# A change to a kernel

A Trainium2 kernel in raw Bass. Each change is traced through the code before it is run; then its result is given, and at the end why.

## The inputs

From the reference program:

~~~python
D_MODEL = 2048
BATCH = 1
SEQ = 256
DEPTH = 2
N_A_LAYERS = DEPTH // 2
N_B_LAYERS = DEPTH - N_A_LAYERS
RWKV_HEAD = 64
RWKV_HEADS = D_MODEL // RWKV_HEAD
D_DECAY_LORA = max(32, int(round(1.8 * D_MODEL ** 0.5 / 32)) * 32)
D_AAA_LORA = max(32, int(round(1.8 * D_MODEL ** 0.5 / 32)) * 32)
D_GATE_LORA = max(32, int(round(0.6 * D_MODEL ** 0.8 / 32)) * 32)
GN_EPS = 64e-5
MOBA_HEAD_DIM = 128
MOBA_HEADS = D_MODEL // MOBA_HEAD_DIM
MOBA_BLOCK = 256
MOBA_TOPK = 3
MOBA_Q_CHUNK = 32
NEG = -1e30
D_FF = ((8 * D_MODEL // 3 + 255) // 256) * 256
ALPHA = (2 * DEPTH) ** 0.25
BETA = (8 * DEPTH) ** -0.25
LN_EPS = 1e-5
kernel_name = "yoco_rwkv7_moba_deepnorm"
_drawn_inputs = setup_inputs
def setup_inputs(seed: int = 0) -> dict:
    key = jax.random.key(seed)
    ks = iter(jax.random.split(key, 40))
    f32 = jnp.float32
    D, F, H, N = D_MODEL, D_FF, RWKV_HEADS, RWKV_HEAD
    A, Bn = N_A_LAYERS, N_B_LAYERS
    HD = MOBA_HEADS * MOBA_HEAD_DIM
    def dense(shape, fan_in, scale=1.0):
        return jax.random.normal(next(ks), shape, f32) * (scale * fan_in ** -0.5)
    def noise(shape, s):
        return jax.random.normal(next(ks), shape, f32) * s
    ratio = jnp.arange(D, dtype=f32) / (D - 1)
    w0_base = -6.0 + 5.0 * ratio ** 0.85 + 0.5
    return {
        "x": jax.random.normal(next(ks), (BATCH, SEQ, D), f32),
        "a_mix": jax.random.uniform(next(ks), (A, 6, D), f32, 0.1, 0.9),
        "a_w_r": dense((A, D, D), D),
        "a_w_k": dense((A, D, D), D),
        "a_w_v": dense((A, D, D), D),
        "a_w_o": dense((A, D, D), D, BETA),
        "a_w0": w0_base[None, :] + noise((A, D), 0.1),
        "a_w1": dense((A, D, D_DECAY_LORA), D, 0.1),
        "a_w2": dense((A, D_DECAY_LORA, D), D_DECAY_LORA, 0.1),
        "a_a0": noise((A, D), 0.1),
        "a_a1": dense((A, D, D_AAA_LORA), D, 0.1),
        "a_a2": dense((A, D_AAA_LORA, D), D_AAA_LORA, 0.1),
        "a_g1": dense((A, D, D_GATE_LORA), D),
        "a_g2": dense((A, D_GATE_LORA, D), D_GATE_LORA),
        "a_k_k": 0.85 + noise((A, D), 0.02),
        "a_k_a": 1.0 + noise((A, D), 0.02),
        "a_r_k": -0.04 + noise((A, H, N), 0.02),
        "a_lnx_w": 1.0 + noise((A, D), 0.02),
        "a_lnx_b": noise((A, D), 0.02),
        "kv_w_k": dense((D, HD), D),
        "kv_w_v": dense((D, HD), D),
        "b_w_q": dense((Bn, D, HD), D),
        "b_w_o": dense((Bn, HD, D), HD, BETA),
        "ffn_w_gate": dense((DEPTH, D, F), D),
        "ffn_w_up": dense((DEPTH, D, F), D),
        "ffn_w_down": dense((DEPTH, F, D), F, BETA),
        "ln1_w": 1.0 + noise((DEPTH, D), 0.02),
        "ln1_b": noise((DEPTH, D), 0.02),
        "ln2_w": 1.0 + noise((DEPTH, D), 0.02),
        "ln2_b": noise((DEPTH, D), 0.02),
    }
def setup_inputs(seed=0):
    import zlib
    import numpy as np
    out = dict(_drawn_inputs(seed))
    spreads = {}
    factors = {'a_w1': 8.0,
     'a_w2': 8.0,
     'a_a0': 5.771,
     'a_a1': 8.0,
     'a_a2': 8.0,
     'a_k_k': 8.0,
     'a_k_a': 8.0,
     'a_r_k': 7.811,
     'a_lnx_w': 8.0,
     'a_lnx_b': 8.0}
    for name, (base, spread) in spreads.items():
        noise = np.random.default_rng([zlib.crc32(name.encode()), seed]).standard_normal(out[name].shape)
        drawn = base * np.exp(spread * noise) if base else spread * noise
        out[name] = __import__('jax').numpy.asarray(drawn.astype(out[name].dtype))
    for name, factor in factors.items():
        out[name] = (out[name] * factor).astype(out[name].dtype)
    return out
~~~

## The kernel

This version passes the check below. Parts that the changes do not touch are left out, as marked.

~~~python
from contextlib import ExitStack
import numpy as np
import concourse.bass as bass
from concourse import mybir
F32 = mybir.dt.float32
F32R = mybir.dt.float32r
ALU = mybir.AluOpType
ACT = mybir.ActivationFunctionType
AX = mybir.AxisListType
P = 128
D = 2048
T = 256
TT = T // P
KT = D // P
# ... lines 15 to 19 left out
KC = 2
# ... lines 21 to 23 left out
FK = 4
FU = FK * 2
# ... lines 26 to 97 left out
class Count:
    def __init__(self, sem):
        self.sem, self.base, self.n = sem, 0, 0
    def up(self, ins):
        ins.then_inc(self.sem, 1)
# ... lines 103 to 112 left out
def trunk(nc, x, rows, rwkv_rows, lora, w, consts, ln_rows, y):
    with ExitStack() as ctx:
        def sem(name):
            return ctx.enter_context(nc.semaphore(name))
# ... lines 117 to 143 left out
            big = sb("big", [P, 124 * 256], stack=early)
# ... lines 145 to 155 left out
        KB = 256
# ... lines 157 to 163 left out
        KN_ = carve(big, 56 * KB, TT, D)
        A_ = carve(big, 72 * KB, TT, D)
        xT = carve(big, 88 * KB, KT, T + 1)
        V_ = carve(big, 88 * KB, TT, D)
        xxT = carve(big, 104 * KB + KB // 2, KT, T)
        LK = big[:, 16 * KB:96 * KB].rearrange("p (n x) -> p n x", n=2)
        rowsn = carve(big, 121 * KB, P)
        rowsl = carve(big, 122 * KB, P)
        xn = K_
        w1 = carve(big, 56 * KB, KT, LR)
        a1 = carve(big, 62 * KB, KT, LR)
        g1 = carve(big, 40 * KB, KT, LG)
        w2 = carve(big, 0, D)
        a2 = carve(big, 8 * KB, D)
        places = {"a2t": [a2t, 0, 28 * KB], "rec2": [rec2, 0, 8192]}
        def tmp(place, *shape):
            n = int(np.prod(shape))
            p = places[place]
            p[1] += n
            assert p[1] <= p[2], place
            return carve(p[0], p[1] - n, *shape)
        masks = carve(big, 121 * KB, C_CAP - C_TI)
        def mask(at, *shape):
            return carve(masks, at - C_TI, *shape)
        tri_i, ind, eye64 = mask(C_TI, P), mask(C_IND, 2), mask(C_I64, CHUNK)
        mask_lv, mask_ar = mask(C_LM, LEVELS, CHUNK), mask(C_AR, 2 * CHUNK)
        G = [tmp(place, 8 * 4 * CHUNK).rearrange("p (l x t n h c) -> p l x t n h c", l=2, x=2, t=TT, n=2, h=2) for place in ("rec2", "a2t")]
        RI = [tmp(place, 2, 4, 3, CHUNK) for place in ("rec2", "a2t")]
        XT = [tmp(place, 2, 4 * CHUNK) for place in ("rec2", "a2t")]
        X, Z, XS = tmp("rec2", 2, 4 * CHUNK), tmp("rec2", 2, 4 * CHUNK), tmp("rec2", 4 * CHUNK)
        BK = tmp("rec2", 2, 2, TT, P)
        UHW = tmp("a2t", 2, 4, 2, CHUNK)
        MQ = tmp("a2t", 2, 3, P)
        S = tmp("a2t", 2, 3, CHUNK)
        PC = carve(pad_ring, 0, 3, 2, 4)
        y_sq = carve(big, 32 * KB, TT, 2 * P)
        parb, parw = carve(a2t, 28 * KB, 2, 2 * P), carve(a2t, 30 * KB, 2, 2 * P)
        g2p = [tmp("rec2", 2, 2 * P) for _ in range(3)]
        E = carve(big, 36 * KB, 2, TT, 2 * P)
        BH = (A_, K_)
        rk = carve(big, 32 * KB, NB)
        ntmp = carve(big, 36 * KB, TT, NB)
        zf = carve(big, 104 * KB + KB // 2, WHOLE * KC, T)
        rawf = raw[:].rearrange("p s k n -> p s (k n)").rearrange("p s (k n) -> p s k n", k=FK)
        H = carve(common, 0, TT, D)
        Zn = carve(common, 16 * KB, TT, D)
        hF = carve(a2t, KT * T, KT, T)
        gtmp = carve(common, 32 * KB, TT, NB)
        wb = carve(big, 40 * KB, 2, D)
        wb_last = carve(a2t, 0, 2, D)
        Kn = carve(big, 40 * KB, TT, D)
        Vn = carve(big, 56 * KB, TT, D)
        Qn = carve(big, 72 * KB, TT, D)
        okept = carve(big, 88 * KB, KEPT, 2, T)
        QKT = [carve(big, (100 + 4 * n) * KB, 2, 4 * P) for n in range(2)]
        Sm = [carve(big, (108 + 3 * n) * KB, 2, 3 * P) for n in range(2)]
        PT = [carve(big, (114 + 3 * n) * KB, 2, 3 * P) for n in range(2)]
        cap = carve(big, 120 * KB, 3 * P)
        raw_landed = [sem(f"raw_landed{s}") for s in range(RING)]
        hi_done, split_done, chunk_used = sem("hi_done"), sem("split_done"), sem("chunk_used")
        bank_free = [sem("bank_free0"), sem("bank_free1")]
# ... lines 225 to 232 stand in the diff
        dve_step = sem("dve_step")
        masks_in, h0_in, wb_in, cap_in = (sem(n) for n in ("masks_in", "h0_in", "wb_in", "cap_in"))
        cum_made, cum_read, decay_done, nat_done = (sem(n) for n in ("cum_made", "cum_read", "decay_done", "nat_done"))
        ix_set, iz_made, iz_set, ixt_made, ixt_set, first_set, moved = (
            sem(n) for n in ("ix_set", "iz_made", "iz_set", "ixt_made", "ixt_set", "first_set", "moved"))
        y_centred, y_squared = sem("y_centred"), sem("y_squared")
        names = ("tr_made arT_set bkT_set g_made g_set av_made av_set uhw_made uhw_set "
                 "post_made s_made s_set y_made y_set")
        lq = [{n: sem(f"lane{s}_{n}") for n in names.split()} for s in range(2)]
        zz_done, idle_set, y_normed, pool_step = (sem(n) for n in ("zz_done", "idle_set", "y_normed", "pool_step"))
        parb_in, parw_in = ([sem(f"{n}{s}") for s in range(2)] for n in ("parb_in", "parw_in"))
        g2_in = [sem(f"g2_in{s}") for s in range(3)]
        bonus_set, last_z = sem("bonus_set"), sem("last_z")
        npar_in, rk_in, sq_asked, sq_done = (sem(n) for n in ("npar_in", "rk_in", "sq_asked", "sq_done"))
        fill_landed = [sem(f"fill_landed{s}") for s in range(RING)]
        fill_used, fill_copied = sem("fill_used"), sem("fill_copied")
        ix_turned, xt_kept = sem("ix_turned"), sem("xt_kept")
        nk_done = sem("nk_done")
        gate_made, gate_kept = sem("gate_made"), sem("gate_kept")
        z_tr, z_tr_done = sem("z_tr"), sem("z_tr_done")
        zt_kept, zhi_done, w_used = sem("zt_kept"), sem("zhi_done"), sem("w_used")
        tile_done = sem("tile_done")
        xhat_done, ln_tr, ln_aff, ln_hi, h_done = (sem(n) for n in ("xhat_done", "ln_tr", "ln_aff", "ln_hi", "h_done"))
        h_tr, hhi_done, hlo_done = (sem(n) for n in ("h_tr", "hhi_done", "hlo_done"))
        qk_tr, qkt_set, s_made, nm_set, p_set, p_normed, pt_made, pt_set, o_made, o_kept, ohi_set, olo_set, s_read = (
            sem(n) for n in ("qk_tr", "qkt_set", "s_made", "nm_set", "p_set", "p_normed", "pt_made", "pt_set", "o_made", "o_kept", "ohi_set", "olo_set", "s_read"))
        y_out = sem("y_out")
        block = ctx.enter_context(nc.Block())
        @block.sync
        def _(sp):
            def chunk(c, s, src):
                if not isinstance(c, int) or c >= RING:
                    sp.wait_ge(split_done, c - (RING - 1))
                sp.dma_start(raw[:, s], src.rearrange("(k p) n -> p k n", p=P)).then_inc(raw_landed[s], 16)
            def stream(c0, mats, kt, col):
                for n, m in enumerate(mats):
                    for j in range(kt // KC):
                        c = n * (kt // KC) + j
                        chunk(c0 + c, c % RING, m[j * KC * P:(j + 1) * KC * P, col])
            def stream_first(c0, m):
                for ch in range(CJ):
                    if RING <= ch < RING + PLAIN:
                        sp.wait_ge(chunk_used, c0 + ch - RING + 1)
                    chunk(c0 + ch, ch % RING, m[ch * KC * P:(ch + 1) * KC * P, 0:NB])
            def blocks(c0, mats, kt, n, n0=0):
                per = len(mats) * kt // KC
                if per % RING:
                    with sp.Fori(0, n // 2) as i:
                        for b in range(2):
                            for j in range(kt // KC):
                                c = b * (kt // KC) + j
                                chunk(i * (2 * per) + (c0 + c), c % RING,
                                      mats[0][j * KC * P:(j + 1) * KC * P, bass.ds(i * (2 * NB) + (n0 + b) * NB, NB)])
                else:
                    with sp.Fori(0, n) as i:
                        stream(i * per + c0, mats, kt, bass.ds(i * NB + n0 * NB, NB))
            xv = x[0].rearrange("(t p) d -> p t d", p=P)
            for b in range(NJ):
                cs = slice(b * NB, (b + 1) * NB)
                sp.dma_start(xn[:, :, cs], xv[:, :, cs]).then_inc(x_in[b], 16)
            sp.wait_ge(wa1_in[1], 16)
            stream(0, [w["k"]], KT, slice(0, NB))
            for b in range(1, NJ):
                stream(b * CJ, [w["k"]], KT, slice(b * NB, (b + 1) * NB))
            blocks(PH["proj"][0] + NJ * CJ, [w["r"]], KT, NJ)
            blocks(PH["proj"][0] + 2 * NJ * CJ, [w["v"]], KT, SOLID)
            def load_g2(g):
                if g >= 3:
                    sp.wait_ge(gate_made, g - 2)
                sp.dma_start(g2p[g % 3], lora["g2"][:, g * 2 * P:(g + 1) * 2 * P].rearrange("(k p) n -> p k n", p=P)).then_inc(g2_in[g % 3], 16)
            for n in range(LATE * KT // FK):
                if n == RING:
                    sp.wait_ge(chunk_used, PH["wo"][0])
                    for g in range(3):
                        load_g2(g)
                s, ch = n % RING, n % (KT // FK)
                cs = slice((EARLY + n // (KT // FK)) * 2 * P, (EARLY + n // (KT // FK) + 1) * 2 * P)
                if n < RING:
                    sp.wait_ge(split_done, PH["wo"][0] - RING + n + 1)
                else:
                    sp.wait_ge(fill_used, n - RING + 1)
                sp.dma_start(rawf[:, s], w["v"][ch * FK * P:(ch + 1) * FK * P, cs].rearrange("(k p) n -> p k n", p=P)).then_inc(fill_landed[s], 16)
            for g in range(3, GROUPS):
                load_g2(g)
            for g in range(WHOLE):
                sp.wait_ge(fill_used, LATE * KT // FK - RING + g + 1)
                sp.dma_start(raw[:, g], w["o"][g * KC * P:(g + 1) * KC * P, 0:NB].rearrange("(k p) n -> p k n", p=P)).then_inc(fill_landed[g], 16)
            for e, (b, ch) in enumerate(ZOUT):
                if e < RING:
                    sp.wait_ge(w_used, e + 1)
                chunk(PH["wo"][0] + e, e % RING, w["o"][ch * KC * P:(ch + 1) * KC * P, b * NB:(b + 1) * NB])
            blocks(PH["wo"][0] + len(ZOUT), [w["o"]], KT, NJ - 2, 2)
            stream_first(PH["up0"][0], w["gate"][0])
            stream(PH["up0"][0] + CJ, [w["up"][0]], KT, slice(0, NB))
            blocks(PH["up0"][0] + 2 * CJ, [w["gate"][0], w["up"][0]], KT, FB - 1, 1)
            blocks(PH["down0"][0], [w["down"][0]], FT, NJ)
            stream_first(PH["kvq"][0], w["kv_k"])
            blocks(PH["kvq"][0] + CJ, [w["kv_k"]], KT, NJ - 1, 1)
            for n, m in enumerate(("kv_v", "q")):
                blocks(PH["kvq"][0] + (n + 1) * NJ * CJ, [w[m]], KT, NJ)
            for e, (b, ch) in enumerate(OUT):
                chunk(PH["ao"][0] + e, e % RING, w["ao"][ch * KC * P:(ch + 1) * KC * P, b * NB:(b + 1) * NB])
            blocks(PH["ao"][0] + 2 * CJ, [w["ao"]], KT, NJ - 2, 2)
            stream_first(PH["up1"][0], w["gate"][1])
            stream(PH["up1"][0] + CJ, [w["up"][1]], KT, slice(0, NB))
            blocks(PH["up1"][0] + 2 * CJ, [w["gate"][1], w["up"][1]], KT, FB - 1, 1)
            blocks(PH["down1"][0], [w["down"][1]], FT, NJ)
            yv = y[0].rearrange("(t p) d -> p t d", p=P)
            for t in range(TT):
                for b in range(NJ):
                    cs = slice(b * NB, (b + 1) * NB)
                    sp.wait_ge(h_done, 3 * TT + t * NJ + b + 1)
                    sp.dma_start(yv[:, t, cs], H[:, t, cs]).then_inc(y_out, 16)
            sp.wait_ge(y_out, 16 * TT * NJ)
        @block.gpsimd
        def _(pool):
            xv = x[0].rearrange("(t p) d -> p t d", p=P)
            nc.gpsimd.memset(idle[:], 0.0).then_inc(idle_set, 1)
            pool.wait_ge(idle_set, 1)
            def wait_aside(k, ready, value):
                pool.wait_ge(ready, value)
                nc.gpsimd.tensor_tensor(idle[:, k:k + 1], idle[:, 0:1], idle[:, 0:1], ALU.mult)
            nc.gpsimd.dma_start(ident[:], consts[:, C_ID:C_ID + P]).then_inc(id_in, 16)
            nc.gpsimd.dma_start(rowsn[0:6 * KT], rows).then_inc(rows_in, 16)
            nc.gpsimd.dma_start(rowsl, ln_rows.rearrange("a b n (k p) -> (a b n k) p", p=P)).then_inc(rows_in, 16)
            pool.wait_ge(x_in[1], 16)
# ... lines 359 to 364 stand in the diff
                nc.gpsimd.dma_start(dst[LR:LR + 1], lora[bias]).then_inc(wa2_in, 16)
            pool.wait_ge(rows_made, 2)
            nc.gpsimd.dma_start(masks, consts[:, C_TI:C_CAP]).then_inc(masks_in, 16)
            pool.wait_ge(lora1_made, 3)
            nc.gpsimd.dma_start(R_, rwkv_rows[0:2].partition_broadcast(P)).then_inc(npar_in, 16)
            pool.wait_ge(lora2_made, 2 * NJ)
            for n in range(NJ):
                if n:
                    pool.wait_ge(nk_done, n)
                nc.gpsimd.dma_start(rk, rwkv_rows[2, n * NB:(n + 1) * NB].partition_broadcast(P)).then_inc(rk_in, 16)
            def load_row(dst, row, g, landed):
                nc.gpsimd.dma_start(dst[:, g % 2], rwkv_rows[row, g * 2 * P:(g + 1) * 2 * P].partition_broadcast(P)).then_inc(landed[g % 2], 16)
            def load_b(g):
                if g >= 2:
                    pool.wait_ge(bonus_set, g - 1)
                load_row(parb, 4, g, parb_in)
            def load_w(g):
                if g >= 2:
                    pool.wait_ge(zz_done, g - 1)
                load_row(parw, 3, g, parw_in)
            pstep = Count(pool_step)
            def then(k, ins):
                pstep.up(ins)
                wait_aside(k, pool_step, pstep.now())
            def naturals(g):
                cs = slice(g * 2 * P, (g + 1) * 2 * P)
                Pi, Pn, Pe = E[:, 0], E[:, 1], L_[:, :, cs]
                pool.wait_ge(decay_done, g + 1)
                then(5, nc.gpsimd.tensor_tensor(Pe, Pe, Pi, ALU.mult))
                nc.gpsimd.tensor_tensor(KN_[:, :, cs], KN_[:, :, cs], Pe, ALU.mult)
                nc.gpsimd.tensor_tensor(R_[:, :, cs], R_[:, :, cs], Pi, ALU.mult)
                for m in BH:
                    last = nc.gpsimd.tensor_tensor(m[:, :, cs], m[:, :, cs], Pn, ALU.mult)
                last.then_inc(nat_done, 1)
            def across(v):
                return v.unsqueeze(1).broadcast_to([P, TT, 2 * P])
            def bonus(g):
                cs = slice(g * 2 * P, (g + 1) * 2 * P)
                def heads(m):
                    return m[:, :, cs].rearrange("p t (h i) -> p t h i", i=HD)
                pool.wait_ge(lq[0]["uhw_made"], g + 1)
                wait_aside(1, lq[1]["uhw_made"], g + 1)
                pool.wait_ge(parb_in[g % 2], 16 * (g // 2 + 1))
                then(2, nc.gpsimd.tensor_tensor(heads(KN_), heads(V_), bsum[:, :, g * 4:(g + 1) * 4].unsqueeze(3).broadcast_to([P, TT, 4, HD]), ALU.mult))
                nc.gpsimd.tensor_tensor(KN_[:, :, cs], KN_[:, :, cs], across(parb[:, g % 2]), ALU.add).then_inc(bonus_set, 1)
            def finish(g):
                yv, vv, gv = (m[:, :, g * 2 * P:(g + 1) * 2 * P] for m in (R_, KN_, L_))
                pool.wait_ge(parw_in[g % 2], 16 * (g // 2 + 1))
                wait_aside(3, gate_kept, g + 1)
                pool.wait_ge(y_normed, g + 1)
                then(4, nc.gpsimd.tensor_tensor(yv, yv, across(parw[:, g % 2]), ALU.mult))
                then(5, nc.gpsimd.tensor_tensor(yv, yv, vv, ALU.add))
                nc.gpsimd.tensor_tensor(yv, yv, gv, ALU.mult).then_inc(zz_done, 1)
            naturals(0)
            pool.wait_ge(chunk_used, PH["wo"][0])
            for g in range(2):
                load_b(g)
                load_w(g)
            for g in range(1, GROUPS):
                naturals(g)
                if g in (4, 5):
# ... lines 426 to 452 left out
        def half(n):
            return slice(n * CHUNK, (n + 1) * CHUNK)
        @block.tensor
        def _(pe):
            mm, tr = nc.tensor.matmul, nc.tensor.transpose
            def chunk(c, ch, parity, kt, hi, lo):
                s = (ch + (CF * parity if kt == FT else 0)) % RING
                pe.wait_ge(split_done, c + (ch + 1))
                for k2 in range(KC):
                    k = ch * KC + k2
                    for t in range(TT):
                        o, tok = ps[:, 2 * parity + t, :], slice(t * P, (t + 1) * P)
                        mm(o, hi[:, k, tok], whi[:, s, k2, :], start=(k == 0), stop=False)
                        mm(o, hi[:, k, tok], wlo[:, s, k2, :], start=False, stop=False)
                        last = mm(o, lo[:, k, tok], whi[:, s, k2, :], start=False, stop=(k == kt - 1))
                last.then_inc(chunk_used, 1)
            def job(c, u, parity, kt, hi, lo):
                pe.wait_ge(bank_free[parity], u + 1)
                for ch in range(kt // KC):
                    chunk(c, ch, parity, kt, hi, lo)
            def last_job(c, u, kt, hi, lo):
                per = kt // KC
                pe.wait_ge(bank_free[1], u + 1)
                for ch in range(per - RING):
                    chunk(c, ch, 1, kt, hi, lo)
                for t in range(TT):
                    tok = slice(t * P, (t + 1) * P)
                    for ch in range(per - RING, per):
                        s = (ch + (CF if kt == FT else 0)) % RING
                        if t == 0:
                            pe.wait_ge(split_done, c + ch + 1)
                        for k2 in range(KC):
                            k = ch * KC + k2
                            mm(ps[:, 2 + t, :], hi[:, k, tok], whi[:, s, k2, :], start=False, stop=False)
                            mm(ps[:, 2 + t, :], hi[:, k, tok], wlo[:, s, k2, :], start=False, stop=False)
                            last = mm(ps[:, 2 + t, :], lo[:, k, tok], whi[:, s, k2, :], start=False, stop=(k == kt - 1))
                        if t == 1:
                            last.then_inc(chunk_used, 1)
                    if t == 0:
                        last.then_inc(tile_done, 1)
            def last_two(c, j, kt, hi, lo):
                job(c, j // 2, 0, kt, hi, lo)
                last_job(c + kt // KC, j // 2, kt, hi, lo)
            def first_job(c, u, ready, ready0):
                pe.wait_ge(bank_free[0], u + 1)
                for ch in range(CJ):
                    pe.wait_ge(ready, ready0 + ch + 1)
                    chunk(c, ch, 0, KT, ahi, alo)
            def jobs(c0, j0, n, kt, hi, lo):
                per = kt // KC
                with pe.Fori(0, n // 2) as i:
                    for b in range(2):
                        job(i * (2 * per) + (c0 + b * per), i + j0 // 2, b, kt, hi, lo)
            pe.wait_ge(id_in, 16)
            pe.wait_ge(rows_in, 32)
            tr(ps[:, 0, 0:6 * KT], rowsn[0:6 * KT], ident[0:6 * KT, 0:6 * KT]).then_inc(rows_made, 1)
            tr(ps[:, 2, 0:P], rowsl, ident[:]).then_inc(rows_made, 1)
            for g in range(KT // KC):
                pe.wait_ge(x_in[g * KC * P // NB], 16)
                if g >= 4:
                    pe.wait_ge(xt_copied, g - 3)
                for k2 in range(KC):
                    for t in range(TT):
                        k = g * KC + k2
                        last = tr(ps[:, 4 + g % 4, k2 * T + t * P:k2 * T + (t + 1) * P], xn[:, t, k * P:(k + 1) * P], ident[:])
                last.then_inc(xt_made, 1)
            pe.wait_ge(xt_copied, KT // KC)
            for n, (m, buf) in enumerate(((w1, L_), (a1, A_))):
# ... lines 521 to 527 stand in the diff
            mx = L_.rearrange("p t (k n) -> p (t k) n", n=T)
            for k in range(KT):
                pe.wait_ge(lmix_done, 2 * KT + k + 1)
                for m in range(2):
                    last = mm(ps[:, 6 + m, 0:T], g1[:, k, m * P:(m + 1) * P], mx[:, k, :], start=(k == 0), stop=(k == KT - 1))
# ... lines 533 to 540 stand in the diff
                for t in range(TT):
                    last = mm(ps[:, 4 + 2 * (n % 2) + t, :], h[0:LR + 1, t * P:(t + 1) * P],
                              m[0:LR + 1, (n % NJ) * NB:(n % NJ + 1) * NB], start=True, stop=True)
                last.then_inc(lora2_made, 1)
            A_of, B_of = (lambda a: ps[:, 4 + 2 * a]), (lambda a: ps[:, 5 + 2 * a])
            def at(g, a, h):
                return (4 * g + 2 * a + h) * HD
            def columns(g, a, h):
                return slice(at(g, a, h), at(g, a, h) + HD)
            def decays(g):
                cs = slice(g * 2 * P, (g + 1) * 2 * P)
                for a in range(2):
                    if g:
                        pe.wait_ge(lq[a]["av_set"], g)
                mm(ps[:, 4], tri_i, L_[:, :, cs], start=True, stop=True)
                for a in range(2):
                    for t in range(TT):
                        last = mm(ps[:, 6, 4 * a + 2 * t:4 * a + 2 * t + 2], L_[:, t, (2 * g + a) * P:(2 * g + a + 1) * P], ind, start=True, stop=True)
                last.then_inc(cum_made, 1)
            def transposes_of(g):
                for a, q in enumerate(lq):
                    if a == 0:
                        pe.wait_ge(nat_done, g + 1)
                    if g > 1:
                        pe.wait_ge(q["y_set"], g - 1)
                    pairs = slice((2 * g + a) * P, (2 * g + a + 1) * P)
                    arT = A_of(a).rearrange("p (n u t c) -> p n t u c", n=2, u=2, t=TT)
                    bkT = B_of(a).rearrange("p (n t c) -> p n t c", n=2, t=TT)
                    for t in range(TT):
                        tr(arT[:, 0, t], KN_[:, t, pairs], ident[:])
                        tr(arT[:, 1, t], R_[:, t, pairs], ident[:])
                    for n in range(2):
                        for t in range(TT):
                            last = tr(bkT[:, n, t], BH[n][:, t, pairs], ident[:])
                    last.then_inc(q["tr_made"], 1)
            def products(g, a):
                q = lq[a]
                pe.wait_ge(q["arT_set"], g + 1)
                pe.wait_ge(q["bkT_set"], g + 1)
                for x in range(2):
                    for t in range(TT):
                        for u in range(2):
                            for h in range(2):
                                last = mm(ps[half(u), 4 + 2 * a + h, (x * TT + t) * P:(x * TT + t + 1) * P], BK[half(h), a, x, t, half(u)],
                                          RI[g % 2][half(h), a, 2 * u + t, 0:2], start=True, stop=True)
                last.then_inc(q["g_made"], 1)
            def each(place):
                for j in range(4):
                    for u in range(2):
                        last = place(j, j // TT, j % TT, half(u))
                return last
            def value_part(g, a):
                q = lq[a]
                if g >= EARLY:
                    pe.wait_ge(fill_copied, g - EARLY + 1)
                pe.wait_ge(q["g_set"], g + 1)
                each(lambda j, h, t, u: mm(A_of(a)[u, half(j)], G[g % 2][u, a, 1, t, 0, h], V_[u, t, columns(g, a, h)],
                                           start=True, stop=True)).then_inc(q["av_made"], 1)
            def quarters(place):
                for j in range(4):
                    for a in range(2):
# ... lines 602 to 689 left out
            def fill(n):
                for _ in range(n):
# ... lines 692 to 704 left out
                    else:
                        k, t = i // TT, i % TT
                        ch = ((g - EARLY) * KT + k) // FK
# ... lines 708 to 710 left out
                        last = mm(ps[:, 3, t * T:(t + 1) * T], xxT[:, k, t * P:(t + 1) * P], rawf[:, s, k % FK],
# ... lines 712 to 726 left out
            def out_parts(n):
                for _ in range(n):
                    g, k2, t = part[0] // 4, part[0] // 2 % 2, part[0] % 2
                    if part[0] % 4 == 0:
                        pe.wait_ge(fill_landed[g], 16 * (LATE * KT // FK // RING + 1))
# ... lines 732 to 837 left out
            def z_chunk(e):
# ... lines 839 to 843 left out
                for k2 in range(KC):
                    k = ch * KC + k2
                    for t in range(TT):
                        o, tok, s = ps[:, 2 * b + t, :], slice(t * P, (t + 1) * P), e % RING
# ... lines 848 to 856 left out
            def normed_job(n, name):
# ... lines 858 to 866 left out
                def plain(t, ch):
                    tok = slice(t * P, (t + 1) * P)
# ... lines 869 to 920 left out
            def heads_tr(i):
# ... lines 922 to 924 left out
                for h in range(2):
                    hs = slice((2 * i + h) * P, (2 * i + h + 1) * P)
# ... lines 927 to 946 left out
            def heads_out(i):
# ... lines 948 to 953 left out
                for h in range(2):
                    hs = slice((2 * i + h) * P, (2 * i + h + 1) * P)
# ... lines 956 to 958 left out
            def out_chunk(e):
# ... lines 960 to 964 left out
                for k2 in range(KC):
                    k = ch * KC + k2
                    for t in range(TT):
                        o, tok, s = ps[:, 2 * b + t, :], slice(t * P, (t + 1) * P), e % RING
# ... lines 969 to 1008 left out
        def _(act):
# ... lines 1010 to 1017 left out
            act.wait_ge(rows_made, 2)
            nc.scalar.copy(mixT[:], ps[:, 0, 0:6 * KT]).then_inc(bank_free[0], 1)
            nc.scalar.copy(lnT[:], ps[:, 2, 0:P]).then_inc(bank_free[1], 1)
            for g in range(KT // KC):
                act.wait_ge(xt_made, g + 1)
                nc.scalar.copy(xT[:, g * KC:(g + 1) * KC, 1:T + 1], ps[:, 4 + g % 4, :].rearrange("p (k t) -> p k t", k=KC)).then_inc(xt_copied, 1)
            split_hi(0, 0, RING)
            def operand_hi(n, g):
                act.wait_ge(mix_done, n * (KT // KC) + g + 1)
                nc.scalar.copy(ahi[:, g * KC:(g + 1) * KC], xxT[:, g * KC:(g + 1) * KC] if n == 2 else mtmp[:, g % 2]).then_inc(mixhi_done, 1)
            act.wait_ge(lora1_made, 1)
            A(hw[0:LR], ps[0:LR, 4, 0:T], ACT.Tanh).then_inc(lora1_copied, 1)
            act.wait_ge(lora1_made, 2)
            nc.scalar.copy(ha[0:LR], ps[0:LR, 5, 0:T]).then_inc(lora1_copied, 1)
# ... lines 1032 to 1034 left out
            for m in range(2):
                A(hg[:, m], ps[:, 6 + m, 0:T], ACT.Sigmoid).then_inc(lora1_copied, 1)
# ... lines 1037 to 1048 left out
            def decays(g):
# ... lines 1050 to 1057 left out
                cs = slice(g * 2 * P, (g + 1) * 2 * P)
# ... lines 1059 to 1114 left out
            def keep(g):
                act.wait_ge(fill_used, (g - EARLY + 1) * (KT // FK))
# ... lines 1117 to 1195 left out
            def z_hi(g, src):
                k = slice(g * KC, (g + 1) * KC)
# ... lines 1198 to 1237 left out
            def ffn(layer):
# ... lines 1239 to 1259 left out
                hidden_hi(u0 + FB - 1, slice((FB - 1) * 4, FB * 4))
# ... lines 1261 to 1292 left out
                act.wait_ge(chunk_used, min(PH["ao"][0], PH["ao"][0] - CJ + i + 1))
                nc.scalar.copy(ahi[:, 2 * i:2 * i + 2], ps[:, 6:8, 0:T]).then_inc(ohi_set, 1)
            def hand_over(i):
                act.wait_ge(chunk_used, PH["ao"][0] - CJ + i + 1)
                nc.scalar.copy(ahi[:, 2 * i:2 * i + 2], okept[:, i]).then_inc(ohi_set, 1)
            A(nsmall[:, 0:1], rstd[:, 0:1], ACT.Exp)
            split_hi(q0 + RING, 0, CJ)
            keep_q(0)
            for p in range(STEPS):
                ahead = q0 + CJ + 4 * p + RING
                if p == 2 or p == 4 or p == 6:
                    keep_q(p // 2)
                split_hi(ahead, 0, 1)
                if p == 5:
                    hand_over(0)
                split_hi(ahead + 1, 0, 1)
                if p:
                    keep_pt(p - 1)
                if p == 5:
                    hand_over(1)
                split_hi(ahead + 2, 0, 1)
                if p == 5:
                    hand_over(2)
                probs(p)
                split_hi(ahead + 3, 0, 1)
                if p == 5:
                    hand_over(3)
                if p:
                    keep_out(p - 1)
            c = PH["ao"][0] + 8 + RING
            split_hi(c, 0, 2)
            keep_pt(STEPS - 1)
            split_hi(c + 2, 0, 1)
            keep_out(STEPS - 1)
            split_hi(c + 3, 0, NJ * CJ - 8 - RING - 3)
            norm_affine(2, PH["up1"][0])
            ffn(1)
        @block.vector
        def _(dve):
            V = nc.vector
            step = Count(dve_step)
            def then(ins):
                step.up(ins)
                dve.wait_ge(dve_step, step.now())
            def rsqrt_seed(dst, src, t):
                I32 = mybir.dt.int32
                then(V.tensor_scalar(t.bitcast(I32), src.bitcast(I32), 1, None, ALU.logical_shift_right))
                then(V.tensor_scalar(dst.bitcast(I32), t.bitcast(I32), -1.0, float(0x5F3759DF), ALU.mult, ALU.add))
            def newton(dst, src, t):
                then(V.tensor_tensor(t, dst, dst, ALU.mult))
                then(V.scalar_tensor_tensor(out=t, in0=t, scalar=-0.5, in1=src, op0=ALU.mult, op1=ALU.mult))
                then(V.scalar_tensor_tensor(out=dst, in0=t, scalar=1.5, in1=dst, op0=ALU.add, op1=ALU.mult))
            def rsqrt(dst, src, t):
                rsqrt_seed(dst, src, t)
                for _ in range(3):
                    newton(dst, src, t)
            def split_lo(c, n, s0=0):
                for ch in range(n):
                    s = (s0 + ch) % RING
                    dve.wait_ge(hi_done, c + (ch + 1))
                    V.tensor_tensor(wlo[:, s], raw[:, s], whi[:, s].bitcast(F32), ALU.subtract).then_inc(split_done, 1)
# ... lines 1354 to 1364 stand in the diff
                                              op0=ALU.mult, op1=ALU.add)
            for n, (m, buf) in enumerate(((1, L_), (4, A_), (5, L_))):
                mx = buf.rearrange("p t (k n) -> p (t k) n", n=T)
# ... lines 1368 to 1373 stand in the diff
                if n:
                    dve.wait_ge(chunk_used, n * NJ * CJ - CJ + g + 1)
                if n < 2 and (g >= 2 or n):
                    dve.wait_ge(act_ready, n * (KT // KC) + g - 1)
                for k2 in range(KC):
                    k = g * KC + k2
                    ins = mixed(xxT[:, k] if n == 2 else mtmp[:, g % 2, k2], m, k)
                ins.then_inc(mix_done, 1)
            def tail(n, g):
                dve.wait_ge(mixhi_done, n * (KT // KC) + g + 1)
                V.tensor_tensor(alo[:, g * KC:(g + 1) * KC], xxT[:, g * KC:(g + 1) * KC] if n == 2 else mtmp[:, g % 2],
                                ahi[:, g * KC:(g + 1) * KC].bitcast(F32), ALU.subtract).then_inc(act_ready, 1)
            def normalise(n, part):
                cs = slice(n * NB, (n + 1) * NB)
                kn, b_, k_ = (m[:, :, cs] for m in (KN_, A_, K_))
                k_k, k_a = (bcast_row(R_[:, j, cs]) for j in range(2))
                nr = [nsmall[:, 16 * j:16 * (j + 1)] for j in range(3)]
                def by_head(m, v, op):
                    for t in range(TT):
                        last = V.tensor_tensor(m[:, t].rearrange("p (h i) -> p h i", i=HD), m[:, t].rearrange("p (h i) -> p h i", i=HD),
                                               v[:, 8 * t:8 * (t + 1)].unsqueeze(2).broadcast_to([P, 8, HD]), op)
                    return last
                if part == 0:
                    dve.wait_ge(bank_free[n % 2], 2 + n // 2)
                    if n == 0:
                        dve.wait_ge(npar_in, 16)
                    V.tensor_tensor(kn, k_, k_k, ALU.mult).then_inc(sq_asked, 1)
                elif part == 1:
                    dve.wait_ge(sq_done, n + 1)
                    for t in range(TT):
                        last = V.tensor_reduce(nr[0][:, 8 * t:8 * (t + 1)], ntmp[:, t].rearrange("p (h i) -> p h i", i=HD), AX.X, ALU.add)
                    then(last)
                    then(V.tensor_scalar(nr[0], nr[0], 1e-24, None, ALU.max))
                    rsqrt(nr[1], nr[0], nr[2])
                    then(V.tensor_scalar(nr[1], nr[1], -1.0, None, ALU.mult))
                elif part == 2:
                    then(V.scalar_tensor_tensor(out=ntmp, in0=b_, scalar=1.0, in1=k_a, op0=ALU.subtract, op1=ALU.mult))
                    then(V.scalar_tensor_tensor(out=k_, in0=ntmp, scalar=1.0, in1=k_, op0=ALU.add, op1=ALU.mult))
                else:
                    then(by_head(kn, nr[1], ALU.mult))
                    then(V.scalar_tensor_tensor(out=b_, in0=kn, scalar=-1.0, in1=b_, op0=ALU.mult, op1=ALU.mult))
            def bonus(n):
                cs = slice(n * NB, (n + 1) * NB)
                dve.wait_ge(bank_free[n % 2], 4 + n // 2)
                dve.wait_ge(rk_in, 16 * (n + 1))
                then(V.tensor_tensor(ntmp, K_[:, :, cs], bcast_row(rk), ALU.mult))
                then(V.tensor_tensor(ntmp, ntmp, R_[:, :, cs], ALU.mult))
                for t in range(TT):
                    last = V.tensor_reduce(bsum[:, t, n * 8:(n + 1) * 8], ntmp[:, t].rearrange("p (h i) -> p h i", i=HD), AX.X, ALU.add)
                last.then_inc(nk_done, 1)
            def bcast_row(v):
                return v.unsqueeze(1).broadcast_to([P, TT, v.shape[-1]])
            def quiet(c0, n, kt=KT):
                per = kt // KC
                with dve.Fori(0, n // 2) as i:
                    split_lo(i * (2 * per) + (c0 + RING), 2 * per)
            def splits(c0, b, asides, n=4):
                for part in range(n):
                    split_lo(c0 + b * CJ + RING + 2 * part, 2, 2 * part % RING)
                    if part < len(asides):
                        asides[part]()
# ... lines 1435 to 1505 left out
            def group_norm(i, part):
                cs = slice(i * 2 * P, (i + 1) * 2 * P)
# ... lines 1508 to 1517 left out
                elif part == 1:
                    V.tensor_tensor(heads(yv), heads(yv), per_head(gsm[:, 1]), ALU.subtract).then_inc(y_centred, 1)
                elif part == 2:
# ... lines 1521 to 1523 left out
                elif part == 3:
                    rsqrt_seed(gsm[:, 3], gsm[:, 2], gsm[:, 4])
                    newton(gsm[:, 3], gsm[:, 2], gsm[:, 4])
                elif part == 4:
# ... lines 1528 to 1581 left out
            def z_lo(g, src):
                k = slice(g * KC, (g + 1) * KC)
                dve.wait_ge(zhi_done, ZMADE[g])
                V.tensor_tensor(alo[:, k], src, ahi[:, k].bitcast(F32), ALU.subtract).then_inc(z_tr_done, 1)
# ... lines 1586 to 1613 left out
            def residual(c0, kt, n):
# ... lines 1615 to 1623 left out
                for b in range(NJ):
                    for ch in range(at, ends[b]):
                        s = ch % RING
                        dve.wait_ge(hi_done, ch + 1)
                        V.tensor_tensor(wlo[:, s], raw[:, s], whi[:, s].bitcast(F32), ALU.subtract).then_inc(split_done, 1)
# ... lines 1629 to 1634 left out
                    cs = slice(b * NB, (b + 1) * NB)
# ... lines 1636 to 1640 left out
            def last_block(c0, kt, n, t):
                c_next = c0 + NJ * kt // KC - (WHOLE if n == 0 else 0)
                cs = slice((NJ - 1) * NB, NJ * NB)
# ... lines 1644 to 1650 left out
                elif t == 0:
# ... lines 1652 to 1669 left out
            def centred(t, b):
                cs = slice(b * NB, (b + 1) * NB)
                V.tensor_scalar(Zn[:, t, cs], Zn[:, t, cs], mv[:, t, 0:1], rstd[:, t:t + 1], ALU.subtract, ALU.mult).then_inc(xhat_done, 1)
            def split_act(n, g):
                dve.wait_ge(ln_aff, (n * TT + 1) * NJ + g // 2 + 1)
                k = slice(g * KC, (g + 1) * KC)
                then(V.tensor_copy(ahi[:, k], hF[:, k]))
                V.tensor_tensor(alo[:, k], hF[:, k], ahi[:, k].bitcast(F32), ALU.subtract).then_inc(ln_hi, 1)
# ... lines 1678 to 1706 left out
            def ffn(layer):
# ... lines 1708 to 1713 left out
                def hidden_lo(i, f0):
                    dve.wait_ge(hhi_done, i + 1)
                    V.tensor_tensor(hTlo[:, f0, :], ps[:, 4:6, :].rearrange("p a (k t) -> p (a k) t", k=2),
                                    hThi[:, f0, :].bitcast(F32), ALU.subtract).then_inc(hlo_done, 1)
# ... lines 1718 to 1726 left out
                hidden_lo(u0 + FB - 1, slice((FB - 1) * 4, FB * 4))
# ... lines 1728 to 1759 left out
            def out_lo(i):
                dve.wait_ge(ohi_set, i + 1)
                V.tensor_tensor(alo[:, 2 * i:2 * i + 2], okept[:, i] if i < KEPT else ps[:, 6:8, 0:T],
                                ahi[:, 2 * i:2 * i + 2].bitcast(F32), ALU.subtract).then_inc(olo_set, 1)
# ... lines 1764 to 1793 left out
            for t in range(TT):
                last_block(PH["down1"][0], FT, 3, t)
                for b in range(NJ):
                    cs = slice(b * NB, (b + 1) * NB)
                    V.scalar_tensor_tensor(out=Zn[:, t, cs], in0=Zn[:, t, cs], scalar=mv[:, t, 0:1], in1=wb_last[:, 0, cs],
                                           op0=ALU.subtract, op1=ALU.mult).then_inc(xhat_done, 1)
                for b in range(NJ):
                    cs = slice(b * NB, (b + 1) * NB)
# ... lines 1802 to 1828 left out
~~~

## The check

Each version is built for the chip and then run in the instruction-level simulator with its race detector on. The run must end, and the outputs must be finite and agree with the reference within bounds. A version can fail by a data race, a semaphore race, a deadlock, NaN or inf, wrong values, a read of memory that it has not written, or a refusal by the build. The simulator fills memory that was never written with NaN and refuses most reads of bytes that still belong to an earlier tile.

## Change 1, to the kernel above

~~~diff
--- before.py
+++ after.py
@@ -225,8 +225,8 @@
         x_in = [sem(f"x_in{b}") for b in range(NJ)]
         rows_in, g1_in, wa2_in, id_in = (sem(n) for n in ("rows_in", "g1_in", "wa2_in", "id_in"))
         wa1_in = [sem("w1_in"), sem("a1_in")]
-        xt_made, xt_copied, xx_done, rows_made = (
-            sem(n) for n in ("xt_made", "xt_copied", "xx_done", "rows_made"))
+        xt_made, xt_copied, xx_done, xx_aside, rows_made = (
+            sem(n) for n in ("xt_made", "xt_copied", "xx_done", "xx_aside", "rows_made"))
         lmix_done, lora1_made, lora1_copied, ones_set, lora2_made, lora2_copied = (
             sem(n) for n in ("lmix_done", "lora1_made", "lora1_copied", "ones_set", "lora2_made", "lora2_copied"))
         mix_done, mixhi_done, act_ready = sem("mix_done"), sem("mixhi_done"), sem("act_ready")
@@ -359,6 +359,10 @@
             nc.gpsimd.dma_start(w1, lora["w1"].rearrange("(k p) n -> p k n", p=P)).then_inc(wa1_in[0], 16)
             nc.gpsimd.dma_start(a1, lora["a1"].rearrange("(k p) n -> p k n", p=P)).then_inc(wa1_in[1], 16)
             nc.gpsimd.dma_start(g1, lora["g1"].rearrange("(k p) n -> p k n", p=P)).then_inc(g1_in, 16)
+            for g in range(1, KT // KC, 2):
+                k = slice(g * KC, (g + 1) * KC)
+                pool.wait_ge(xt_copied, g + 1)
+                nc.gpsimd.tensor_tensor(xxT[:, k], xT[:, k, 0:T], xT[:, k, 1:T + 1], ALU.subtract).then_inc(xx_aside, 1)
             pool.wait_ge(xt_made, KT // KC)
             for dst, m, bias in ((w2, "w2", "w0"), (a2, "a2", "a0")):
                 nc.gpsimd.dma_start(dst[0:LR], lora[m]).then_inc(wa2_in, 16)
@@ -521,7 +525,8 @@
                 pe.wait_ge(wa1_in[n], 16)
                 mx = buf.rearrange("p t (k n) -> p (t k) n", n=T)
                 for k in range(KT):
-                    pe.wait_ge(lmix_done, n * KT + k + 1)
+                    if k % FK == 0:
+                        pe.wait_ge(lmix_done, n * KT + k + FK)
                     last = mm(ps[0:LR, 4 + n, 0:T], m[:, k, :], mx[:, k, :], start=(k == 0), stop=(k == KT - 1))
                 last.then_inc(lora1_made, 1)
             pe.wait_ge(g1_in, 16)
@@ -533,8 +538,9 @@
             last.then_inc(lora1_made, 1)
             pe.wait_ge(wa2_in, 64)
             pe.wait_ge(ones_set, 2)
-            pe.wait_ge(lora1_copied, 4)
             for n in range(2 * NJ):
+                if n < 2:
+                    pe.wait_ge(lora1_copied, 2 + 2 * n)
                 if n >= 2:
                     pe.wait_ge(lora2_copied, n - 1)
                 h, m = ((hw, w2), (ha, a2))[n // NJ]
@@ -1354,11 +1360,6 @@
             then(V.memset(xT[:, :, 0:1], 0.0))
             V.memset(hw[LR:LR + 1], 1.0).then_inc(ones_set, 1)
             V.memset(ha[LR:LR + 1], 1.0).then_inc(ones_set, 1)
-            for g in range(KT // KC):
-                dve.wait_ge(xt_copied, g + 1)
-                k = slice(g * KC, (g + 1) * KC)
-                V.tensor_tensor(xxT[:, k], xT[:, k, 0:T], xT[:, k, 1:T + 1], ALU.subtract).then_inc(xx_done, 1)
-            dve.wait_ge(xx_done, KT // KC)
             dve.wait_ge(bank_free[0], 1)
             def mixed(out, m, k):
                 return V.scalar_tensor_tensor(out=out, in0=xxT[:, k], scalar=mixT[:, m * KT + k:m * KT + k + 1], in1=xT[:, k, 1:T + 1],
@@ -1368,6 +1369,12 @@
                 if n == 2:
                     dve.wait_ge(lora1_made, 1)
                 for k in range(KT):
+                    if n == 0 and k % (2 * KC) == 0:
+                        dve.wait_ge(xt_copied, k // KC + 1)
+                        V.tensor_tensor(xxT[:, k:k + KC], xT[:, k:k + KC, 0:T], xT[:, k:k + KC, 1:T + 1], ALU.subtract).then_inc(xx_done, 1)
+                        dve.wait_ge(xx_done, k // (2 * KC) + 1)
+                    elif n == 0 and k % KC == 0:
+                        dve.wait_ge(xx_aside, k // (2 * KC) + 1)
                     mixed(mx[:, k], m, k).then_inc(lmix_done, 1)
             split_lo(0, RING)
             def mix(n, m, g):
~~~

### Trace

1. The diff, hunk by hunk.
- Semaphores: `xx_aside` is added beside `xx_done`.
- GpSimd: four new `tensor_tensor` subtracts for g = 1, 3, 5, 7. Each reads `xT[:, k, 0:T]` and `xT[:, k, 1:T + 1]`, writes `xxT[:, k]` and increments `xx_aside`.
- TensorE, lora1 loop: `lmix_done` is waited once per FK = 4 k tiles, for `n * KT + k + FK`.
- TensorE, lora2 loop: the single wait `lora1_copied >= 4` becomes 2 at n = 0 and 4 at n = 1.
- VectorE: the eight-trip subtract loop and its `dve.wait_ge(xx_done, KT // KC)` are removed.
- VectorE, lmix loop at n = 0: the even chunks are subtracted in place, and the odd chunks wait on `xx_aside`.

2. Shapes and placement. KT = 16 and KC = 2, so there are 8 chunks. `xT` starts at float 88*256 = 22528 and holds 16*257 = 4112 floats, ending at 26640. `xxT` starts at 104*256+128 = 26752 and holds 4096, ending at 30848. `rowsn` starts at 121*256 = 30976. Nothing overlaps. The new GpSimd operands are all in SBUF, fp32, with the same 128 partitions, and the subtract is an elementwise op. PSUM is not touched, so the operands are legal.

3. Chunk bookkeeping on VectorE at n = 0.
- k = 0: `0 % 4 == 0`, wait `xt_copied >= 1`, subtract chunk 0, `xx_done` = 1, wait 1.
- k = 1: neither branch is taken; chunk 0 is already finished.
- k = 2: `elif`, wait `xx_aside >= 1`, which is GpSimd's g = 1, k tiles 2 and 3.
- k = 8: wait `xt_copied >= 5`, subtract tiles 8 and 9, `xx_done` = 3, wait 8//4+1 = 3.
- k = 14: wait `xx_aside >= 4`, the g = 7 subtract.

Every chunk is made exactly once, and before `mixed` reads it. `mixed` also reads `xT[:, k, 1:T + 1]` of odd chunks. That is ordered through GpSimd, which waited `xt_copied >= g + 1` before it incremented `xx_aside`. The Trainium skill's GPSIMD page says a write completes when the data has landed for all eight cores, so the semaphore is a true signal. These reads close.

4. Does the same-engine dependency on VectorE hold? The skill's Vector page says a same-engine read-after-write needs a semaphore. The in-place subtract is followed by `dve.wait_ge(xx_done, k // (2 * KC) + 1)`, so it is covered. The highest `xx_done` value is now 4. The only printed wait for 8 was the removed one; a wait in left-out lines cannot be judged.

5. TensorE lora1 waits. n = 0: k = 0 waits 4, k = 4 waits 8, k = 12 waits 16. n = 1: k = 0 waits 20, k = 12 waits 32. VectorE posts one increment per k, 16 per n, so each value is reached. The third mix reuses `L_` only after `lora1_made >= 1`, which follows the n = 0 matmuls that read it. At n = 0 VectorE makes all 16 mixes without depending on the matmuls, so the coarser wait closes no cycle.

6. TensorE lora2 waits. `lora1_copied` is incremented by ScalarE: the Tanh of bank 4 gives 1, the copy of bank 5 gives 2, and the sigmoids of banks 6 and 7 give 3 and 4. n = 0 writes `ps[:, 4 + t]`, banks 4 and 5, whose readers are copies 1 and 2. It waits 2. n = 1 writes banks 6 and 7 and waits 4. The operand `hw` is complete at 1, and `ha`, first used at n = 4, is complete at 2. All the increments come from one strict-FIFO engine, and `ones_set >= 2` still stands in front for the rows at LR. The bank reuse closes.

7. Can the GpSimd waits stall the rest? GpSimd waits `xt_copied` 2, 4, 6, 8. ScalarE posts these after `xt_made`, and TensorE posts `xt_made` from `x_in` and `xt_copied` of four chunks earlier. The w1, a1 and g1 DMAs are issued before the new loop, and the w2 and a2 DMAs come after it. TensorE needs `wa2_in >= 64` only after lora1. Sync needs `wa1_in[1]`, whose DMA is already issued. There is no cycle in the printed waits.

8. Who writes each byte that the new GpSimd subtract reads? `xT` has T + 1 = 257 columns per k. ScalarE writes columns 1 to 256: `nc.scalar.copy(xT[:, g * KC:(g + 1) * KC, 1:T + 1], ...)`. Column 0 is written by another engine: `then(V.memset(xT[:, :, 0:1], 0.0))` on VectorE, which covers all 16 k tiles. The first new source is `xT[:, k, 0:T]`, columns 0 to 255, so at g = 1 it reads column 0 of tiles 2 and 3.

9. Is that memset ordered before the GpSimd read? `then` increments `dve_step` and makes only VectorE wait for it, which orders the memset before VectorE's own subtracts. That was enough while VectorE did all eight. GpSimd's printed waits up to the read are `idle_set` (its own), `x_in[1]` (a DMA) and `xt_copied`.

The chain behind `xt_copied` is ScalarE's copy, which waits `xt_made` and earlier `rows_made`. TensorE waits `id_in`, `rows_in`, `x_in` and `xt_copied`. Those semaphores come from DMAs, TensorE and ScalarE, and none comes from VectorE. `ones_set`, which follows the memset on VectorE, is first waited by TensorE after lora1. `xx_done`, `lmix_done` and `dve_step` are not waited by GpSimd here.

ScalarE's opening lines 1010 to 1017 are left out, so a VectorE wait there cannot be excluded outright. In the printed code, nothing orders the memset before the read.

10. Does the timing hide it? The memset probably runs long before the first transposes are copied out, so the value read would likely be 0.0 and the results right. The check has a race detector, however, and the pair is a VectorE write and a GpSimd read of the same bytes with no semaphore path. The skill's overview says engines run in parallel and are synchronised only through semaphores. The same missing edge exists at g = 3, 5 and 7.

11. Remaining place: reuse after the new read. `V_` and later data overwrite the `xT` area. VectorE waits `xx_aside >= 4` before finishing its mixes, and the later phases depend on those mixes, so no write-after-read fault arises there.

12. Weighing. The counts, the PSUM reuse, the semaphore values and the operands all hold. The one open edge is column 0 of `xT`: the VectorE memset against GpSimd's `xT[:, k, 0:T]`, met first at g = 1. The likely outcome is a reported data race; a NaN read would need the memset to be late, which is unlikely.

Verdict before the run: it fails with a data race (chance of passing: 7 in 100).

### Result

The version failed with a data race.

~~~text
RaceCondition: Single-core race (core 0)
READ(big) without proper synchronization with prior op WRITE(big) which is DVE instruction #1, but this READ is only synchronized with DVE instructions through #0.
Prior Instruction I-14366 : DVE Memset out=[dt.float32@big_set+22528:[[31744, 128], [257, 16]]] mode=Const constant=0  update:S[dve_step]++1
Current Instruction I-1804 :  PL TensorTensor wait:S[xt_copied]>=2 out=[dt.float32@big_set+27264:[[31744, 128], [1, 512]]] in=[dt.float32@big_set+23042:[[31744, 128], [257, 2], [1, 256]], dt.float32@big_set+23043:[[31744, 128], [257, 2], [1, 256]]] op=AluOpType.subtract  update:S[xx_aside]++1
~~~

## Trying a fix

Step 9 found this. The WRITE, DVE instruction #1, is the column 0 memset at 22528; the READ, I-1804, is the g = 1 subtract starting at 23042, waiting only `xt_copied` >= 2. One `ones_set` >= 2 wait before the loop orders all four subtracts.

~~~diff
--- before.py
+++ after.py
@@ -360,4 +360,5 @@
             nc.gpsimd.dma_start(a1, lora["a1"].rearrange("(k p) n -> p k n", p=P)).then_inc(wa1_in[1], 16)
             nc.gpsimd.dma_start(g1, lora["g1"].rearrange("(k p) n -> p k n", p=P)).then_inc(g1_in, 16)
+            pool.wait_ge(ones_set, 2)
             for g in range(1, KT // KC, 2):
                 k = slice(g * KC, (g + 1) * KC)
~~~

VectorE waits for the `xT` memset through `dve_step` before it issues the two memsets that raise `ones_set` to 2, so the new wait covers column 0 for g = 1, 3, 5 and 7. Those memsets need nothing from GpSimd, so no cycle appears, and both printed increments are counted. The remaining risk is a second race behind the first, in the split `lora1_copied` waits or in left-out lines. Chance of passing: 88 in 100.

The patched version passed the check.

The pass confirms for the simulator that the `ones_set` wait closes the race and that no second fault lay behind it; the patched version was not run on a chip. The patch cures the fault. It also holds GpSimd for the `hw` and `ha` row memsets, which its subtracts do not read, and keeps all of the change. One wait covers the four reads, so no printed place is left to mend. No run tested another hunk alone.

## Why change 1 failed

The message reports the missing synchronization, and the rule that decides the case is this: a read on one engine needs a semaphore path from another engine's write. The skill's overview agrees that engines run in parallel and meet only through semaphores. Before the change VectorE did all eight subtracts, and `then` made it wait on `dve_step` after the memset.

The edge is missing on a chip too: a late memset would give the first token's subtract stale bytes. The likely timing, with the memset long finished, would hide it (not run).

The trace in hindsight. The forecast was right. Steps 8 and 9 decided it, and they hold. The recounted values agree: 26640 as the end of `xT`, 26752 as the start of `xxT`, waits of 4 to 32 on `lmix_done`, and `xx_aside` up to 4. Step 9 left open a VectorE wait in ScalarE's unprinted opening lines; the message settles that none covers the memset. The pass of the patched version settles, for the simulator, the doubts about the coarser `lmix_done` waits, the split `lora1_copied` wait and the later reuse of `xT`. Step 10's view that timing hides a wrong value rests on a guess (not run).

To carry over. When part of a loop moves to another engine, list every writer of each byte it reads, border columns included, and check that a semaphore path, direct or through other engines, leads from each write to the new engine's read; a same-engine wait after a memset does not by itself give the engine that takes over such a path.
